# Two-layer transformer with attention, convolution, Fourier mixing and squared-ReLU MLP

A Trainium2 kernel in raw Bass, and a series of changes to it. Each change is traced through the code, then its result is given.

The kernel keeps a 512 by 1024 activation in `x` as four 128-token tiles and runs two layers on it, each engine with its own instruction stream and, except for `sync`, which loops over weight blocks, its own layer loop. Weights stream through the two raw slots of `w_raw` and are split into high and low parts in four-slot rings, `w_hi` and `w_lo`, so that `three` can form each product from three matmuls. The vector engine normalises `x` with `centre` and `scale`, the tensor engine transposes the tiles, and the scalar and vector engines split the transposed halves into `h_hi` and `h_lo`. Order between engines comes from semaphores. The count of each one listed in `PER_LAYER` grows by `PER_LAYER[name]` in each layer, and `wait` waits for it at `l * PER_LAYER[name] + n`.

## The inputs

The reference program's inputs, by name, type and shape:

~~~text
x: float32 [1, 512, 1024]
ln_in_g: float32 [1024]
ln_in_b: float32 [1024]
w_in: float32 [2, 1024, 2048]
conv_w: float32 [2, 3, 256]
sink: float32 [2, 4]
qn_g: float32 [2, 64]
kn_g: float32 [2, 64]
grp_g: float32 [2, 1024]
w_out: float32 [2, 1024, 1024]
ln1_g: float32 [2, 1024]
ln1_b: float32 [2, 1024]
w1: float32 [2, 1024, 4096]
w2: float32 [2, 4096, 1024]
ln2_g: float32 [2, 1024]
ln2_b: float32 [2, 1024]
~~~

## The kernel

This version passes the check below. Parts that the changes do not touch are left out, as marked.

~~~python
import math
from contextlib import ExitStack
import numpy as np
import concourse.bass as bass
from concourse import mybir
F32 = mybir.dt.float32
F32R = mybir.dt.float32r
ALU = mybir.AluOpType
ACT = mybir.ActivationFunctionType
AX_X = mybir.AxisListType.X
P = 128
D_MODEL = 1024
SEQ = 512
DEPTH = 2
HEAD_DIM = 64
GROUP = 256
D_FF = 4 * D_MODEL
WINDOW = 128
GRID_W = 64
AXIS_DIM = HEAD_DIM // 2
ROPE_THETA = 10000.0
LN_EPS = 1e-5
RMS_EPS = 1e-6
ALPHA = (2 * DEPTH) ** 0.25
A_HEADS = 4
TOK = SEQ // P
KT = D_MODEL // P
BANK = 512
BLOCK = 2048
RAW = 2
RING = 4
IN_BLOCKS = 2 * D_MODEL // (BLOCK // KT)
OUT_BLOCKS = 4
CHUNKS = 4
CHUNK_BLOCKS = 8
MLP0 = IN_BLOCKS + OUT_BLOCKS
BLOCKS = MLP0 + CHUNKS * CHUNK_BLOCKS
MLP_G0 = 48
CHUNK_G = 16
QK = GROUP + P
QK_HEADS = QK // HEAD_DIM
UNITS = 32
HALF = SEQ // 2 + 1
COL_CONV, COL_GRP, COL_SINK = 0, 6, 10
N_COLS = 14
PER_LAYER = dict(
    w_hi=BLOCKS, w_lo=BLOCKS, products=MLP_G0 + CHUNKS * CHUNK_G,
    turned=4 * TOK, h_hi=4 * TOK, h_lo=4 * TOK,
    stats=16, moments=8, var_ready=8, rstd=8, centred=8, normed=8, rows=32,
    param=32, head_gain=16,
    qk_gain=TOK, qk_square=TOK, dv_copied=TOK, qk_sum=TOK, qk_eps=TOK, qk_rstd=1, qk_unit=TOK,
    rope_cos=TOK, rope_sin=2 * TOK, qk_roped=TOK, tk_copied=TOK, aq_hi=2, aq_lo=2, bu_copied=2,
    conv_step=8, conv_out=2, group_square=4, square_added=2, square_sum=2,
    mix_hi=12, mix_lo=12, square_mean=10, group_rstd=10,
    qk_turned=4, k_hi=2, k_lo=2, dq_copied=2, dq_hi=2, dq_lo=2, freq=2, freq_copied=2, mixed=2, sine_copied=2, fourier_step=4, fourier_out=2,
    scores=UNITS, biased=16, row_max=UNITS, neg_max=UNITS, sink_exp=16, probs=UNITS, denom=4,
    inv_denom=8, head_out=8, out_square=8, out_gained=8, mix_turned=8, prob_turned=UNITS, prob_copied=UNITS, attended=UNITS,
    added=4 * 8 + CHUNKS * 8, relu=32, hidden_square=32, hidden_hi=32, hidden_lo=32,
)
def head_of(j, kv):
    return 2 * kv + j
def unit(u):
    qb, j, kv = (u % 16) // 4, (u // 2) % 2, u % 2
    if u >= 16:
        return True, j, kv, qb, 0, TOK
    return False, j, kv, qb, max(0, qb - 1), min(TOK, qb + 2)
STAGES = 3
TURN_LAG, VALUE_LAG = 1, 1
STEPS = UNITS + VALUE_LAG
def quad_scaled_in(step):
    q, rest = divmod(step - VALUE_LAG - 3, 4)
    return q if rest == 0 and q >= 0 else None
def quad_turned_in(step):
    return quad_scaled_in(step - 1)
def w_items(g, t0=0, t1=TOK):
    return [("w", g, t, n) for t in range(t0, t1) for n in range(2)]
SIDE_STEPS = {-1: [("s", 0)], 0: w_items(0, 0, 1), 4: [("s", 1)],
# ... lines 78 to 82 left out
SIDE = sum((SIDE_STEPS[_step] for _step in sorted(SIDE_STEPS)), [])
FIRST_OF = {}
for _step in sorted(SIDE_STEPS):
    FIRST_OF[_step] = sum(len(SIDE_STEPS[_s]) for _s in SIDE_STEPS if _s < _step)
TAIL = len(SIDE)
SIDE += w_items(3, 3, 4) + [("t", t, half) for t in (2, 3) for half in range(2)]
NORM_AT = {24: 0, 28: 1}
def sides_of(step):
    return range(FIRST_OF[step], FIRST_OF[step] + len(SIDE_STEPS[step])) if step in SIDE_STEPS else ()
def kind_before(k, kind):
    return sum(s[0] == kind for s in SIDE[:k])
def adds_before(k):
    return kind_before(k, "w")
def last_add(k):
    return max([adds_before(i) + 1 for i in range(k) if SIDE[i][0] == "w" and SIDE[i][2:] == SIDE[k][2:]], default=0)
def build(nc, x_in, w_in, cols_in, rows_in, qk_gain_in, head_gain_in, rope_in, dist_in, dft_in, head_dft_in, ident_in, out):
    ctx = ExitStack()
    with ctx:
        sems = {}
        def sem(name):
            sems[name] = ctx.enter_context(nc.semaphore(name))
            return sems[name]
        base = (nc.sbuf_base + 31) // 32 * 32
        top = [base]
        def place(name, shape, dt=F32, at=None):
            size = 4 * math.prod(shape[1:])
            offset = top[0] if at is None else at
            t = nc.alloc_sbuf_tensor_at(name, list(shape), dt, offset=offset)
            if at is None:
                top[0] += (size + 31) // 32 * 32
                assert top[0] <= nc.sbuf_usable_end, (name, top[0])
            return t, offset
# ... lines 115 to 125 left out
        def share(name, shape, dt=F32):
            t, _ = place(name, shape, dt, at=rest[0])
            rest[0] += 4 * math.prod(shape[1:])
            assert rest[0] <= at_hid + 2 * 4 * KT * SEQ
            return t
# ... lines 131 to 182 left out
        bank = [ctx.enter_context(nc.psum_tensor(f"bank{i}", [P, BANK], F32)) for i in range(8)]
# ... lines 184 to 192 left out
        def at_(l, name, n):
            return l * PER_LAYER[name] + n
        def wait(eng, l, name, n):
            eng.wait_ge(sems[name], at_(l, name, n))
        def turn_bank(which, t, half):
            return bank[6 + SIDE.index(("t", t, half)) % 2 if which else 4 + 2 * (t % 2) + half]
        def turned_half(which, t, half):
            place_in_h = (slice(None), slice(4 * half, 4 * half + 4), slice(t * P, (t + 1) * P))
            return turn_bank(which, t, half)[:].rearrange("p (c n) -> p c n", c=4), place_in_h
        def turned_quad(q):
            src = bank[4 + q % 2][:, GROUP:].rearrange("p (c n) -> p c n", c=2)
            g, t = 2 + q // 4, q % 4
            return src, (slice(None), slice(2 * g, 2 * g + 2), slice(t * P, (t + 1) * P))
        def chunk_bank(g, last):
            return bank[(g + 4) % 8 if last else g]
        block = ctx.enter_context(nc.Block())
        @block.sync
        def _(sp):
            def load_weights(b):
                sp.dma_start(w_raw[:, b, :], w_in[b]).then_inc(w_landed[b], 16)
            def load_tile(t):
                sp.dma_start(x[:, t, :], x_in[t]).then_inc(x_landed[t], 16)
            load_tile(0)
            load_weights(0)
            sp.wait_ge(x_landed[0], 16)
            load_tile(1)
            load_weights(1)
            load_tile(2)
            load_tile(3)
            sp.dma_start(rope[:], rope_in).then_inc(const_landed, 16)
            sp.dma_start(dist[:], dist_in).then_inc(const_landed, 16)
            sp.dma_start(dft[:], dft_in).then_inc(const_landed, 16)
            sp.dma_start(head_dft[:], head_dft_in).then_inc(const_landed, 16)
            with sp.Fori(1, DEPTH * BLOCKS // RAW) as i:
                for s in range(RAW):
                    sp.wait_ge(sems["w_lo"], i * RAW + (s + 1 - RAW))
                    sp.dma_start(w_raw[:, s, :], w_in[bass.ds(i * RAW + s, 1)].rearrange("a p n -> p (a n)")).then_inc(w_landed[s], 16)
            for t in range(TOK):
                sp.wait_ge(sems["normed"], DEPTH * PER_LAYER["normed"] + t + 1)
                sp.dma_start(out[t], x[:, t, :]).then_inc(out_written, 16)
            sp.wait_ge(out_written, 16 * TOK)
        @block.tensor
        def _(pe):
            pe.wait_ge(ident_landed, 16)
            pe.wait_ge(const_set, 2)
            def three(dst, s_hi, s_lo, m_hi, m_lo, first, last):
                pe.matmul(dst, s_hi, m_hi, start=first, stop=False)
                pe.matmul(dst, s_hi, m_lo, start=False, stop=False)
                return pe.matmul(dst, s_lo, m_hi, start=False, stop=last)
            def turn_half(l, which, t, half):
                for c in range(4):
                    ct = 4 * half + c
                    last = pe.transpose(turn_bank(which, t, half)[:, c * P:(c + 1) * P], x[:, t, ct * P:(ct + 1) * P], ident[:])
                last.then_inc(sems["turned"], 1)
            def turn(l, t):
                wait(pe, l, "normed", t + 1)
                if t >= 2:
                    wait(pe, l, "h_lo", 2 * (t - 2) + 2)
                turn_half(l, 0, t, 0)
                turn_half(l, 0, t, 1)
            def w_cols(b, kt, width, c0, n):
                o = kt * width + c0
                return w_hi[:, b % RING, o:o + n], w_lo[:, b % RING, o:o + n]
            def block_ready(l, b):
                wait(pe, l, "w_lo", b + 1)
            def keep_warm(n):
                for _ in range(n):
                    pe.transpose(bank[0][:, 0:P], ident[:], ident[:])
# ... lines 261 to 263 left out
            with pe.Fori(0, DEPTH) as l:
# ... lines 265 to 282 left out
                for m in range(8):
# ... lines 284 to 294 left out
                    last.then_inc(sems["products"], 1)
                wait(pe, l, "aq_lo", 2)
                wait(pe, l, "bu_copied", 2)
                for j in range(4):
# ... lines 299 to 311 left out
                def side(k):
                    item = SIDE[k]
                    b = bank[6 + k % 2]
                    if k >= 2:
                        before = SIDE[k - 2][0]
                        if before == "s":
                            wait(pe, l, "square_mean", kind_before(k - 2, "s") + 1)
                        elif before == "w":
                            wait(pe, l, "added", adds_before(k - 2) + 1)
                        else:
                            wait(pe, l, "h_lo", 8 + kind_before(k - 2, "t") + 1)
                    if item[0] == "s":
                        g = item[1]
                        wait(pe, l, "square_added", g + 1)
                        if g == 0:
                            wait(pe, l, "conv_out", 2)
                        for t in range(TOK):
                            last = pe.matmul(b[:, t:t + 1], sqg[:, 0, t * P:(t + 1) * P], ones[:], start=True, stop=True)
                        last.then_inc(sems["square_sum"], 1)
                    elif item[0] == "w":
                        _, g, t, n = item
                        if (t, n) == (0, 0):
                            block_ready(l, IN_BLOCKS + g)
                        if g < 2:
                            wait(pe, l, "mix_lo", 2 * g + 2)
                        else:
                            wait(pe, l, "mix_lo", 4 + 4 * (g - 2) + t + 1)
                        for j in range(2):
                            c = 2 * g + j
                            last = three(b[:], mix_hi[:, c, t * P:(t + 1) * P], mix_lo[:, c, t * P:(t + 1) * P],
                                         *w_cols(IN_BLOCKS + g, j, D_MODEL, n * BANK, BANK), j == 0, j == 1)
                        last.then_inc(sems["products"], 1)
                    else:
                        _, t, half = item
                        wait(pe, l, "normed", TOK + t + 1)
                        turn_half(l, 1, t, half)
                side(0)
                for ct in range(2):
                    wait(pe, l, "freq_copied", ct + 1)
                    pe.matmul(bank[4 + ct][:, 0:HALF], head_dft[:, 0, :], freq[:, ct, 0:HALF], start=True, stop=True)
                    pe.matmul(bank[4 + ct][:, HALF:SEQ], head_dft[:, 1, :], freq[:, ct, HALF:SEQ],
                              start=True, stop=True).then_inc(sems["mixed"], 1)
                def turn_quad(q):
                    wait(pe, l, "out_gained", q + 1)
                    for j in range(2):
                        last = pe.transpose(bank[4 + q % 2][:, GROUP + j * P:GROUP + (j + 1) * P],
                                            head_gained[:, q % 2, j * P:(j + 1) * P], ident[:])
                    last.then_inc(sems["mix_turned"], 1)
                for s in range(STEPS):
                    if s < UNITS:
                        in_d, j, kv, qb, k0, k1 = unit(s)
                        if s == 0:
                            wait(pe, l, "k_lo", 2)
                        if s == 16:
                            wait(pe, l, "dq_lo", 2)
# ... lines 367 to 402 left out
                def hidden(b, m, kt, t0, t1, first, last):
                    s_hi, s_lo = w_cols(b, kt, 2 * P, (m % 2) * P, P)
                    c = slice(t0 * P, t1 * P)
                    return three(bank[m][:, c], s_hi, s_lo, h_hi[:, kt, c], h_lo[:, kt, c], first, last)
                def rest_of_chunk(c, last_chunk):
                    def ready(i):
                        pe.wait_ge(sems["w_lo"], l * BLOCKS + c * CHUNK_BLOCKS + (MLP0 + i + 1))
                    for m in range(4, 8):
                        if m % 2 == 0:
# ... lines 412 to 430 left out
                def hidden_early(m):
                    if m % 2 == 0:
                        block_ready(l, MLP0 + m // 2)
                    for kt in range(KT):
                        if m == 0 and kt == KT // 2:
                            turn_quad(7)
                        hidden(m // 2, m, kt, 0, 2, kt == 0, kt == KT - 1)
# ... lines 438 to 454 left out
                def chunk(c, last_chunk):
                    pe.wait_ge(sems["added"], l * PER_LAYER["added"] + c * 8 + (32 - 4))
                    for kt in range(KT):
                        for m in range(4):
                            if kt == 0 and m % 2 == 0:
                                pe.wait_ge(sems["w_lo"], l * BLOCKS + c * CHUNK_BLOCKS + (MLP0 + m // 2 + 1))
                            last = hidden(m // 2, m, kt, 0, TOK, kt == 0, kt == KT - 1)
                            if kt == KT - 1:
                                last.then_inc(sems["products"], 1)
                    pe.wait_ge(sems["added"], l * PER_LAYER["added"] + c * 8 + 32)
                    rest_of_chunk(c, last_chunk)
                with pe.Fori(1, CHUNKS - 1) as c:
# ... lines 467 to 469 left out
        def _(act):
            act.dma_start(ident[:], ident_in).then_inc(ident_landed, 16)
            def split(l, b, released=None):
                act.wait_ge(w_landed[b % RAW], l * (16 * BLOCKS // RAW) + 16 * (b // RAW + 1))
                if released is not None:
                    wait(act, l, "products", released)
                act.copy(w_hi[:, b % RING, :], w_raw[:, b % RAW, :]).then_inc(sems["w_hi"], 1)
            def stream_high(l, which, t, half):
                wait(act, l, "turned", 8 * which + 2 * t + half + 1)
                src, dst = turned_half(which, t, half)
                act.copy(h_hi[dst], src).then_inc(sems["h_hi"], 1)
            def split_in_chunk(l, c, i, released):
                b = MLP0 + i
                act.wait_ge(w_landed[b % RAW], l * (16 * BLOCKS // RAW) + c * (16 * CHUNK_BLOCKS // RAW) + 16 * (b // RAW + 1))
                act.wait_ge(sems["products"], l * PER_LAYER["products"] + c * CHUNK_G + (MLP_G0 + released))
                act.copy(w_hi[:, b % RING, :], w_raw[:, b % RAW, :]).then_inc(sems["w_hi"], 1)
            act.wait_ge(const_set, 2)
# ... lines 487 to 491 left out
            with act.Fori(0, DEPTH) as l:
# ... lines 493 to 520 left out
                def square(j, src):
                    act.activation(sqg[:, j, :], src, ACT.Square).then_inc(sems["group_square"], 1)
                def mix_high(g, j, src):
                    c = 2 * g + j
                    act.activation(mix_hi[:, c, :], src, ACT.Copy, scale=cols[:, COL_GRP + c:COL_GRP + c + 1]).then_inc(sems["mix_hi"], 1)
# ... lines 526 to 541 left out
                def square_head_out(q):
                    wait(act, l, "head_out", q + 1)
                    if q >= 1:
                        wait(act, l, "out_square", q)
                    act.activation(head_square[:], head_out[:, q % 2, :], ACT.Square,
                                   accum_out=head_ss[:, q % 2:q % 2 + 1]).then_inc(sems["out_square"], 1)
                def mix_high_quad(q):
                    wait(act, l, "mix_turned", q + 1)
                    src, dst = turned_quad(q)
                    act.copy(mix_hi[dst], src).then_inc(sems["mix_hi"], 1)
                def side(k):
                    if SIDE[k][0] == "t":
                        stream_high(l, 1, SIDE[k][1], SIDE[k][2])
                def split_half(b, half, released):
                    if half == 0:
                        act.wait_ge(w_landed[b % RAW], l * (16 * BLOCKS // RAW) + 16 * (b // RAW + 1))
                        wait(act, l, "products", released)
                    c = slice(half * BLOCK // 2, (half + 1) * BLOCK // 2)
                    done = act.copy(w_hi[:, b % RING, c], w_raw[:, b % RAW, c])
                    if half == 1:
                        done.then_inc(sems["w_hi"], 1)
                for s in range(STEPS):
# ... lines 564 to 572 left out
                    if s < UNITS:
# ... lines 574 to 578 left out
                        if in_d:
                            wait(act, l, "prob_turned", s - STAGES + 1)
                            act.activation(stage[:, s % STAGES, 0:n], bank[s % 2][:, 0:n], ACT.Exp, bias=bias,
                                           scale=HEAD_DIM ** -0.5, accum_out=p_sum[:, quad, i:i + 1]).then_inc(sems["probs"], 1)
                        else:
                            head = head_of(j, kv)
# ... lines 585 to 611 left out
                def chunk(c, before_second_half):
                    split_in_chunk(l, c, 2, 0)
                    split_in_chunk(l, c, 3, 0)
                    for m in range(8):
                        act.wait_ge(sems["products"], l * PER_LAYER["products"] + c * CHUNK_G + (MLP_G0 + m + 1))
                        if m >= 2:
                            act.wait_ge(sems["hidden_square"], l * 32 + c * KT + (m - 1))
# ... lines 619 to 631 left out
                    def next_chunk():
                        split_in_chunk(l, c, 8, 12)
                        split_in_chunk(l, c, 9, 12)
# ... lines 635 to 642 left out
        def _(dve):
            dve.memset(ones[:], 1.0).then_inc(const_set, 1)
            dve.memset(half_neg[:], -0.5).then_inc(const_set, 1)
            def split(l, b):
                wait(dve, l, "w_hi", b + 1)
                dve.tensor_tensor(w_lo[:, b % RING, :], w_raw[:, b % RAW, :], w_hi[:, b % RING, :].bitcast(F32),
                                  ALU.subtract).then_inc(sems["w_lo"], 1)
            def split_in_chunk(l, c, i):
                b = MLP0 + i
                dve.wait_ge(sems["w_hi"], l * BLOCKS + c * CHUNK_BLOCKS + (b + 1))
                dve.tensor_tensor(w_lo[:, b % RING, :], w_raw[:, b % RAW, :], w_hi[:, b % RING, :].bitcast(F32),
                                  ALU.subtract).then_inc(sems["w_lo"], 1)
            def row_stats(t, n):
                dve.bn_stats(bn[:, t, n, :], x[:, t, n * BANK:(n + 1) * BANK]).then_inc(sems["stats"], 1)
            def variance(k, t, stats_done):
                counted = dve.to_reg(8 * k + stats_done)
                dve.wait_ge(x_landed[t], 16)
                dve.wait_ge(sems["stats"], counted)
                dve.bn_aggr(moments[:, t, :], bn[:, t, :, :].rearrange("p a b -> p (a b)")).then_inc(sems["moments"], 1)
                dve.wait_ge(sems["moments"], 4 * k + (t + 1))
                eps = LN_EPS / ALPHA ** 2 if not isinstance(k, int) or k else LN_EPS
                dve.tensor_scalar(var_eps[:, t:t + 1], moments[:, t, 1:2], eps, None, ALU.add).then_inc(sems["var_ready"], 1)
            def centre(k, t):
                dve.wait_ge(sems["moments"], 4 * k + (t + 1))
                dve.wait_ge(sems["rows"], 16 * k + 16)
                dve.scalar_tensor_tensor(out=x[:, t, :], in0=x[:, t, :], scalar=moments[:, t, 0:1], in1=rows[:, 0:D_MODEL],
                                         op0=ALU.subtract, op1=ALU.mult).then_inc(sems["centred"], 1)
            def scale(k, t):
                dve.wait_ge(sems["rstd"], 4 * k + (t + 1))
                dve.wait_ge(sems["centred"], 4 * k + (t + 1))
                dve.scalar_tensor_tensor(out=x[:, t, :], in0=x[:, t, :], scalar=rstd[:, t:t + 1], in1=rows[:, D_MODEL:],
                                         op0=ALU.mult, op1=ALU.add).then_inc(sems["normed"], 1)
            def normalise(k, t):
                centre(k, t)
                scale(k, t)
            def low_half(l, which, t, half):
                wait(dve, l, "h_hi", 8 * which + 2 * t + half + 1)
                src, dst = turned_half(which, t, half)
                dve.tensor_tensor(h_lo[dst], src, h_hi[dst].bitcast(F32), ALU.subtract).then_inc(sems["h_lo"], 1)
            def stream_low(l, which, t):
                low_half(l, which, t, 0)
                low_half(l, which, t, 1)
            def input_stats(t):
                dve.wait_ge(x_landed[t], 16)
                row_stats(t, 0)
                row_stats(t, 1)
                variance(0, t, 2 * t + 2)
            input_stats(0)
            normalise(0, 0)
            input_stats(1)
            stream_low(0, 0, 0)
            normalise(0, 1)
            dve.wait_ge(sems["w_lo"], 1)
            split(0, 1)
            stream_low(0, 0, 1)
            input_stats(2)
            normalise(0, 2)
            input_stats(3)
            stream_low(0, 0, 2)
            normalise(0, 3)
            with dve.Fori(0, DEPTH) as l:
                dve.wait_ge(sems["param"], l * 32 + 32)
                stream_low(l, 0, 3)
                split(l, 2)
                split(l, 3)
                for t in range(TOK):
                    wait(dve, l, "products", t + 1)
                    wait(dve, l, "qk_square", t + 1)
                    wait(dve, l, "dv_copied", t + 1)
                    dve.tensor_tensor(qkr[:, t, :], bank[t][:, 0:QK], qk_gain[:], ALU.mult).then_inc(sems["qk_gain"], 1)
                    dve.tensor_reduce(qk_ss[:, t, :], sqd[:, t % 2, :].rearrange("p (h d) -> p h d", h=QK_HEADS), AX_X, ALU.add)\
                       .then_inc(sems["qk_sum"], 1)
                    wait(dve, l, "qk_sum", t + 1)
                    dve.tensor_scalar(qk_ss[:, t, :], qk_ss[:, t, :], 1.0 / HEAD_DIM, RMS_EPS, ALU.mult, ALU.add)\
                       .then_inc(sems["qk_eps"], 1)
# ... lines 718 to 721 left out
                for t in range(TOK):
                    heads = qkr[:, t, :].rearrange("p (h d) -> p h d", h=QK_HEADS)
                    dve.tensor_tensor(heads, heads, qk_r[:, t, :].unsqueeze(2).to_broadcast([P, QK_HEADS, HEAD_DIM]),
                                      ALU.mult).then_inc(sems["qk_unit"], 1)
                for t in range(TOK):
                    heads = qkr[:, t, :].rearrange("p (h d) -> p h d", h=QK_HEADS)
# ... lines 728 to 730 left out
                    dve.tensor_tensor(rope_a[:].rearrange("p (h d) -> p h d", h=QK_HEADS), heads,
                                      rope[:, 0:1, t, :].to_broadcast([P, QK_HEADS, HEAD_DIM]), ALU.mult).then_inc(sems["rope_cos"], 1)
                    m = AXIS_DIM // 2
                    quarters = qkr[:, t, :].rearrange("p (h f m) -> p h f m", h=2 * QK_HEADS, f=2)
                    turned = rope_b[:].rearrange("p (h f m) -> p h f m", h=2 * QK_HEADS, f=2)
                    for f in range(2):
                        sines = rope[:, 1, t, :].rearrange("p (a f m) -> p a f m", a=2, f=2)[:, :, f, :]
                        for_heads = sines.unsqueeze(1).to_broadcast([P, QK_HEADS, 2, m])
                        src = quarters[:, :, 1 - f, :].rearrange("p (h a) m -> p h a m", a=2)
                        dst = turned[:, :, f, :].rearrange("p (h a) m -> p h a m", a=2)
                        dve.tensor_tensor(dst, src, for_heads, ALU.mult).then_inc(sems["rope_sin"], 1)
                    wait(dve, l, "rope_cos", t + 1)
                    wait(dve, l, "rope_sin", 2 * t + 2)
                    dve.tensor_tensor(qkr[:, t, :], rope_a[:], rope_b[:], ALU.add).then_inc(sems["qk_roped"], 1)
                split(l, 6)
                split(l, 7)
                for j in range(2):
                    wait(dve, l, "aq_hi", j + 1)
                    dve.scalar_tensor_tensor(out=aq_lo[:, j, :], in0=bank[j][:], scalar=HEAD_DIM ** -0.5, in1=aq_hi[:, j, :].bitcast(F32),
                                             op0=ALU.mult, op1=ALU.subtract).then_inc(sems["aq_lo"], 1)
                split(l, 8)
                split(l, 9)
                for j in range(2):
                    wait(dve, l, "products", 12 + j + 1)
                    wait(dve, l, "bu_copied", j + 1)
                    z, o = bz[:, j, :], bo[:, j, :]
                    tap = [cols[:, COL_CONV + 2 * i + j:COL_CONV + 2 * i + j + 1] for i in range(3)]
                    dve.tensor_tensor(z, bank[4 + j][:], z, ALU.mult).then_inc(sems["conv_step"], 1)
                    wait(dve, l, "conv_step", 4 * j + 1)
                    dve.tensor_scalar(o, z, tap[1], None, ALU.mult).then_inc(sems["conv_step"], 1)
                    wait(dve, l, "conv_step", 4 * j + 2)
                    dve.scalar_tensor_tensor(out=o[:, 1:SEQ], in0=z[:, 0:SEQ - 1], scalar=tap[0], in1=o[:, 1:SEQ],
                                             op0=ALU.mult, op1=ALU.add).then_inc(sems["conv_step"], 1)
                    wait(dve, l, "conv_step", 4 * j + 3)
                    dve.scalar_tensor_tensor(out=o[:, 0:SEQ - 1], in0=z[:, 1:SEQ], scalar=tap[2], in1=o[:, 0:SEQ - 1],
                                             op0=ALU.mult, op1=ALU.add).then_inc(sems["conv_step"], 1)
                split(l, 10)
                for j in range(2):
                    wait(dve, l, "products", 14 + j + 1)
                    wait(dve, l, "conv_step", 4 * j + 4)
                    dve.tensor_tensor(bo[:, j, :], bank[6 + j][:], bo[:, j, :], ALU.mult).then_inc(sems["conv_out"], 1)
                for j in range(2):
                    wait(dve, l, "k_hi", j + 1)
                    dve.tensor_tensor(keys_lo[:, j, :], bank[2 + j][:], (dk_hi, ak_hi)[j][:].bitcast(F32), ALU.subtract)\
                       .then_inc(sems["k_lo"], 1)
                split(l, 11)
                def mix_low(g, j, src):
                    c = 2 * g + j
                    wait(dve, l, "mix_hi", c + 1)
                    dve.scalar_tensor_tensor(out=mix_lo[:, c, :], in0=src, scalar=cols[:, COL_GRP + c:COL_GRP + c + 1],
                                             in1=mix_hi[:, c, :].bitcast(F32), op0=ALU.mult, op1=ALU.subtract).then_inc(sems["mix_lo"], 1)
                def mean_square(dst, src, done):
                    dve.tensor_scalar(dst, src, ALPHA ** 2 / GROUP, ALPHA ** 2 * RMS_EPS, ALU.mult, ALU.add).then_inc(sems["square_mean"], 1)
                def scale_quad(q):
                    b = q % 2
                    wait(dve, l, "attended", 4 * q + 4)
                    total = p_sum[:, b, :]
                    if q < 4:
                        dve.tensor_tensor(den[:, b, :], p_sum[:, b, :], sink_e[:, b, :], ALU.add).then_inc(sems["denom"], 1)
                        wait(dve, l, "denom", q + 1)
                        total = den[:, b, :]
# ... lines 792 to 796 left out
                    dve.tensor_tensor(head_out[:, b, :].rearrange("p (h d) -> p h d", h=4),
                                      bank[4 + b][:, 0:GROUP].rearrange("p (h d) -> p h d", h=4),
                                      inv[:, b, :].unsqueeze(2).to_broadcast([P, 4, HEAD_DIM]), ALU.mult).then_inc(sems["head_out"], 1)
                def mix_low_quad(q):
                    g, t = 2 + q // 4, q % 4
                    wait(dve, l, "out_square", q + 1)
                    mean_square(mean_sq[:, g, t:t + 1], head_ss[:, q % 2:q % 2 + 1], q)
                    wait(dve, l, "mix_hi", 4 + q + 1)
                    src, dst = turned_quad(q)
                    dve.tensor_tensor(mix_lo[dst], src, mix_hi[dst].bitcast(F32), ALU.subtract).then_inc(sems["mix_lo"], 1)
                mix_low(0, 0, bo[:, 0, :])
                mix_low(0, 1, bo[:, 1, :])
                def side(k):
                    item = SIDE[k]
                    b = bank[6 + k % 2]
                    if item[0] == "s":
                        g = item[1]
                        wait(dve, l, "square_sum", g + 1)
                        mean_square(mean_sq[:, g, :], b[:, 0:TOK], g)
                    elif item[0] == "w":
                        _, g, t, n = item
                        wait(dve, l, "products", 16 + adds_before(k) + 1)
                        if n == 0:
                            wait(dve, l, "group_rstd", g + 1 if g < 2 else 2 + 4 * (g - 2) + t + 1)
                        if last_add(k):
                            wait(dve, l, "added", last_add(k))
                        xs = x[:, t, n * BANK:(n + 1) * BANK]
                        dve.scalar_tensor_tensor(out=xs, in0=b[:], scalar=group_r[:, g, t:t + 1], in1=xs, op0=ALU.mult, op1=ALU.add)\
                           .then_inc(sems["added"], 1)
                        if g == 3:
                            wait(dve, l, "added", adds_before(k) + 1)
                            row_stats(t, n)
                            if n == 1:
                                variance(2 * l + 1, t, 2 * t + 2)
                    else:
                        low_half(l, 1, item[1], item[2])
                side(0)
                for ct in range(2):
                    wait(dve, l, "sine_copied", ct + 1)
                    cosine, o = bank[4 + ct], co[:, ct, :]
                    dve.tensor_tensor(o[:, 1:HALF - 1], cosine[:, 1:HALF - 1], sine[:, ct, :], ALU.subtract).then_inc(sems["fourier_step"], 1)
                    dve.tensor_tensor(o[:, SEQ - 1:HALF - 1:-1], cosine[:, 1:HALF - 1], sine[:, ct, :], ALU.add).then_inc(sems["fourier_step"], 1)
                    dve.tensor_copy(o[:, 0:HALF:HALF - 1], cosine[:, 0:HALF:HALF - 1]).then_inc(sems["fourier_out"], 1)
                for s in range(STEPS):
                    if s < UNITS:
# ... lines 842 to 847 left out
                        if not in_d:
# ... lines 849 to 852 left out
                            dve.scalar_tensor_tensor(out=stage[:, s % STAGES, 0:n], in0=dist[:, d0:d0 + n], scalar=2.0 ** (-8.0 * (head + 1) / A_HEADS),
                                                     in1=bank[s % 2][:, 0:n], op0=ALU.mult, op1=ALU.add).then_inc(sems["biased"], 1)
                            wait(dve, l, "biased", s + 1)
                            dve.reduce_max(mx[:, sl], stage[:, s % STAGES, 0:n], AX_X).then_inc(sems["row_max"], 1)
                            wait(dve, l, "row_max", s + 1)
                            dve.tensor_scalar(neg_mx[:, sl], mx[:, sl], cols[:, COL_SINK + head:COL_SINK + head + 1], -1.0,
                                              ALU.max, ALU.mult).then_inc(sems["neg_max"], 1)
                        else:
                            dve.reduce_max(mx[:, sl], bank[s % 2][:, 0:n], AX_X).then_inc(sems["row_max"], 1)
                            wait(dve, l, "row_max", s + 1)
                            dve.tensor_scalar(neg_mx[:, sl], mx[:, sl], -HEAD_DIM ** -0.5, None, ALU.mult).then_inc(sems["neg_max"], 1)
                    for k in sides_of(s):
                        side(k)
# ... lines 866 to 883 left out
                scale(2 * l + 1, 3)
                wait(dve, l, "w_lo", 14)
                side(TAIL + 4)
                side(TAIL + 5)
                def chunk(c, last):
                    split_in_chunk(l, c, 2)
                    split_in_chunk(l, c, 3)
                    for m in range(9):
                        if m < 8:
# ... lines 893 to 895 left out
                            r = stage[:, m % 2, :]
                            dve.tensor_tensor(y[:, m % 2, :], r, r, ALU.mult).then_inc(sems["hidden_square"], 1)
                        if m >= 1:
                            i = m - 1
# ... lines 900 to 910 left out
                    for g in range(8):
                        n, t = g // 4, g % 4
                        dve.wait_ge(sems["products"], l * PER_LAYER["products"] + c * CHUNK_G + (MLP_G0 + 8 + g + 1))
                        if g == 0:
                            dve.wait_ge(sems["added"], l * PER_LAYER["added"] + c * 8 + 32)
                        xs = x[:, t, n * BANK:(n + 1) * BANK]
                        dve.tensor_tensor(xs, chunk_bank(g, last)[:], xs, ALU.add).then_inc(sems["added"], 1)
                        if g == 3 and not last:
                            split_in_chunk(l, c, 8)
# ... lines 920 to 933 left out
                    chunk(c, False)
                chunk(CHUNKS - 1, True)
                with dve.If(l < DEPTH - 1):
                    stream_low(l + 1, 0, 1)
                    stream_low(l + 1, 0, 2)
        @block.gpsimd
        def _(pool):
            def load_params(l):
                pool.dma_start(cols[:], cols_in[bass.ds(l, 1)].rearrange("a p n -> p (a n)")).then_inc(sems["param"], 16)
                pool.dma_start(qk_gain[:], qk_gain_in[bass.ds(l, 1)].to_broadcast([P, QK])).then_inc(sems["param"], 16)
            def load_rows(k):
                if not isinstance(k, int):
                    pool.wait_ge(sems["normed"], 4 * k)
                pool.dma_start(rows[:], rows_in[bass.ds(k, 1)].to_broadcast([P, 2 * D_MODEL])).then_inc(sems["rows"], 16)
            def power(dst, src, n):
                return pool.tensor_tensor(dst, src, half_neg[:, 0:n], ALU.pow)
            def layer_norm_rstd(k, t0=0, t1=TOK):
                for t in range(t0, t1):
                    pool.wait_ge(sems["var_ready"], 4 * k + (t + 1))
                    power(rstd[:, t:t + 1], var_eps[:, t:t + 1], 1).then_inc(sems["rstd"], 1)
            def split_low(l, b):
                wait(pool, l, "w_hi", b + 1)
                pool.tensor_tensor(w_lo[:, b % RING, :], w_raw[:, b % RAW, :], w_hi[:, b % RING, :].bitcast(F32),
                                   ALU.subtract).then_inc(sems["w_lo"], 1)
            load_rows(0)
            load_params(0)
            pool.wait_ge(const_set, 2)
            layer_norm_rstd(0, 0, 1)
            split_low(0, 0)
            layer_norm_rstd(0, 1)
            with pool.Fori(0, DEPTH) as l:
                wait(pool, l, "qk_eps", TOK)
                power(qk_r[:].rearrange("p t h -> p (t h)"), qk_ss[:].rearrange("p t h -> p (t h)"), TOK * QK_HEADS)\
                    .then_inc(sems["qk_rstd"], 1)
                wait(pool, l, "conv_step", 8)
                pool.dma_start(head_gain[:].rearrange("p g n -> p (g n)"), head_gain_in[bass.ds(l, 1)].to_broadcast([P, 2 * GROUP]))\
                    .then_inc(sems["head_gain"], 16)
                for g in range(2):
                    wait(pool, l, "group_square", 2 * g + 2)
                    pool.tensor_tensor(sqg[:, 0, :], sqg[:, 0, :], sqg[:, 1, :], ALU.add).then_inc(sems["square_added"], 1)
                    wait(pool, l, "square_mean", g + 1)
                    power(group_r[:, g, :], mean_sq[:, g, :], TOK).then_inc(sems["group_rstd"], 1)
                wait(pool, l, "head_gain", 16)
                for q in range(8):
                    g, t = q // 4, q % 4
                    if q >= 5:
                        layer_norm_rstd(2 * l + 1, q - 5, q - 4)
                    wait(pool, l, "head_out", q + 1)
                    if q >= 2:
                        wait(pool, l, "mix_turned", q - 1)
                    pool.tensor_tensor(head_gained[:, q % 2, :], head_out[:, q % 2, :], head_gain[:, g, :], ALU.mult)\
                        .then_inc(sems["out_gained"], 1)
                    wait(pool, l, "square_mean", 2 + q + 1)
                    power(group_r[:, 2 + g, t:t + 1], mean_sq[:, 2 + g, t:t + 1], 1).then_inc(sems["group_rstd"], 1)
                    if q == 0:
                        for j in range(2):
                            wait(pool, l, "dq_hi", j + 1)
                            pool.tensor_tensor(dq_lo[:, j, :], dq[:, j, :], dq_hi[:, j, :].bitcast(F32), ALU.subtract).then_inc(sems["dq_lo"], 1)
                    if q == 2:
                        split_low(l, 12)
# ... lines 994 to 1001 left out
def lay_out(x, ln_in_g, ln_in_b, w_in, conv_w, sink, qn_g, kn_g, grp_g, w_out, ln1_g, ln1_b, w1, w2, ln2_g, ln2_b):
# ... lines 1003 to 1008 left out
    def columns(name, n, perm=None):
        return order[name] + (np.arange(n) if perm is None else perm)
    def tiles(w, n_rows, width):
        return w.reshape(n_rows, P, width).transpose(1, 0, 2).reshape(P, n_rows * width)
# ... lines 1013 to 1045 left out
    qk_gain = np.stack([np.concatenate([np.tile(a["qn_g"][l], 4), np.tile(a["kn_g"][l], 2)])
# ... lines 1047 to 1071 left out
def kernel(**inputs):
    import concourse.bacc as bacc
    from concourse.bass_utils import run_bass_kernel_spmd
    nc = bacc.Bacc("TRN2", target_bir_lowering=False, num_devices=1)
    arrays, args = {}, []
    for name, array in lay_out(**inputs).items():
        arrays[f"in_{name}"] = np.ascontiguousarray(array)
        args.append(nc.dram_tensor(f"in_{name}", array.shape, mybir.dt.from_np(array.dtype), kind="ExternalInput").ap())
    out = nc.dram_tensor("out_h", (TOK, P, D_MODEL), F32, kind="ExternalOutput").ap()
    build(nc, *args, out)
    result = run_bass_kernel_spmd(nc, [arrays], core_ids=[0])
    return result.results[0]["out_h"].reshape(1, SEQ, D_MODEL)
~~~

## The check

Each version is built for the chip and then run in the instruction-level simulator with its race detector on. The run must end, and the outputs must be finite and agree with the reference within bounds. A version can fail by a data race (a PSUM bank conflict among them), a semaphore race, a deadlock, NaN or inf, wrong values, a read of memory that it has not written, or a refusal by the build. The simulator fills memory that was never written with NaN and refuses most reads of bytes that still belong to an earlier tile.

## Change 1, to the kernel above

~~~diff
--- before.py
+++ after.py
@@ -46,7 +46,7 @@
 PER_LAYER = dict(
     w_hi=BLOCKS, w_lo=BLOCKS, products=MLP_G0 + CHUNKS * CHUNK_G,
     turned=4 * TOK, h_hi=4 * TOK, h_lo=4 * TOK,
-    stats=16, moments=8, var_ready=8, rstd=8, centred=8, normed=8, rows=32,
+    stats=16, moments=8, var_ready=8, rstd=8, centred=8, normed=16, rows=32,
     param=32, head_gain=16,
     qk_gain=TOK, qk_square=TOK, dv_copied=TOK, qk_sum=TOK, qk_eps=TOK, qk_rstd=1, qk_unit=TOK,
     rope_cos=TOK, rope_sin=2 * TOK, qk_roped=TOK, tk_copied=TOK, aq_hi=2, aq_lo=2, bu_copied=2,
@@ -228,9 +228,11 @@
                     sp.wait_ge(sems["w_lo"], i * RAW + (s + 1 - RAW))
                     sp.dma_start(w_raw[:, s, :], w_in[bass.ds(i * RAW + s, 1)].rearrange("a p n -> p (a n)")).then_inc(w_landed[s], 16)
             for t in range(TOK):
-                sp.wait_ge(sems["normed"], DEPTH * PER_LAYER["normed"] + t + 1)
-                sp.dma_start(out[t], x[:, t, :]).then_inc(out_written, 16)
-            sp.wait_ge(out_written, 16 * TOK)
+                for half in range(2):
+                    sp.wait_ge(sems["normed"], DEPTH * PER_LAYER["normed"] + 2 * t + half + 1)
+                    c = slice(half * BANK, (half + 1) * BANK)
+                    sp.dma_start(out[t, :, c], x[:, t, c]).then_inc(out_written, 16)
+            sp.wait_ge(out_written, 2 * 16 * TOK)
         @block.tensor
         def _(pe):
             pe.wait_ge(ident_landed, 16)
@@ -240,12 +242,12 @@
                 pe.matmul(dst, s_hi, m_lo, start=False, stop=False)
                 return pe.matmul(dst, s_lo, m_hi, start=False, stop=last)
             def turn_half(l, which, t, half):
+                wait(pe, l, "normed", 2 * TOK * which + 2 * t + half + 1)
                 for c in range(4):
                     ct = 4 * half + c
                     last = pe.transpose(turn_bank(which, t, half)[:, c * P:(c + 1) * P], x[:, t, ct * P:(ct + 1) * P], ident[:])
                 last.then_inc(sems["turned"], 1)
             def turn(l, t):
-                wait(pe, l, "normed", t + 1)
                 if t >= 2:
                     wait(pe, l, "h_lo", 2 * (t - 2) + 2)
                 turn_half(l, 0, t, 0)
@@ -343,7 +345,6 @@
                         last.then_inc(sems["products"], 1)
                     else:
                         _, t, half = item
-                        wait(pe, l, "normed", TOK + t + 1)
                         turn_half(l, 1, t, half)
                 side(0)
                 for ct in range(2):
@@ -670,8 +671,11 @@
             def scale(k, t):
                 dve.wait_ge(sems["rstd"], 4 * k + (t + 1))
                 dve.wait_ge(sems["centred"], 4 * k + (t + 1))
-                dve.scalar_tensor_tensor(out=x[:, t, :], in0=x[:, t, :], scalar=rstd[:, t:t + 1], in1=rows[:, D_MODEL:],
-                                         op0=ALU.mult, op1=ALU.add).then_inc(sems["normed"], 1)
+                for half in range(2):
+                    c = slice(half * BANK, (half + 1) * BANK)
+                    dve.scalar_tensor_tensor(out=x[:, t, c], in0=x[:, t, c], scalar=rstd[:, t:t + 1],
+                                             in1=rows[:, D_MODEL + half * BANK:D_MODEL + (half + 1) * BANK],
+                                             op0=ALU.mult, op1=ALU.add).then_inc(sems["normed"], 1)
             def normalise(k, t):
                 centre(k, t)
                 scale(k, t)
@@ -943,7 +947,7 @@
                 pool.dma_start(qk_gain[:], qk_gain_in[bass.ds(l, 1)].to_broadcast([P, QK])).then_inc(sems["param"], 16)
             def load_rows(k):
                 if not isinstance(k, int):
-                    pool.wait_ge(sems["normed"], 4 * k)
+                    pool.wait_ge(sems["normed"], 8 * k)
                 pool.dma_start(rows[:], rows_in[bass.ds(k, 1)].to_broadcast([P, 2 * D_MODEL])).then_inc(sems["rows"], 16)
             def power(dst, src, n):
                 return pool.tensor_tensor(dst, src, half_neg[:, 0:n], ALU.pow)
~~~

The change splits each `scale` into two column halves that each raise `normed`, doubles that semaphore's per-layer count, and rewrites the shown waits on it and the output stores to work by halves. Two things are to be checked: whether every wait on `normed` names the count at which the data it guards is final, and whether `load_rows` overwrites `rows` only after every half has read it.

`scale` now issues two instructions per tile, on columns 0 to 511 and then 512 to 1023, and each raises `normed`. Four tiles make 8 raises per normalisation, so a half of tile `t` in normalisation `k` is done at `8 * k + 2 * t + half + 1`. `turn_half` waits for `16 * l + 8 * which + 2 * t + half + 1`, where `which` 0 means `k = 2 * l` and `which` 1 means `k = 2 * l + 1`. Its four transposes read exactly that half's 512 columns. The stores wait for `32 + 2 * t + half + 1`, the count for `k = 4`, and 8 stores of 16 make the final 128. Each wait names the raise that finishes its columns.

Normalisations 0 to `k - 1` raise `normed` `8 * k` times together. Normalisation `k` cannot add to that count early, because `centre` waits for `rows` at `16 * k + 16`, which needs this very load. Each `scale` also waits for `centred` of its tile. At `8 * k` every `centre` and both halves of every `scale` have therefore read `rows`, and the DMA overwrites nothing still in use.

Verdict: it passes the check.

Result: the version passed the check.

## Change 2, to the kernel above

~~~diff
--- before.py
+++ after.py
@@ -670,8 +670,11 @@
             def scale(k, t):
                 dve.wait_ge(sems["rstd"], 4 * k + (t + 1))
                 dve.wait_ge(sems["centred"], 4 * k + (t + 1))
-                dve.scalar_tensor_tensor(out=x[:, t, :], in0=x[:, t, :], scalar=rstd[:, t:t + 1], in1=rows[:, D_MODEL:],
-                                         op0=ALU.mult, op1=ALU.add).then_inc(sems["normed"], 1)
+                for half in range(2):
+                    c = slice(half * BANK, (half + 1) * BANK)
+                    dve.scalar_tensor_tensor(out=x[:, t, c], in0=x[:, t, c], scalar=rstd[:, t:t + 1],
+                                             in1=rows[:, D_MODEL + half * BANK:D_MODEL + (half + 1) * BANK],
+                                             op0=ALU.mult, op1=ALU.add).then_inc(sems["normed"], 1)
             def normalise(k, t):
                 centre(k, t)
                 scale(k, t)
~~~

The change splits the instruction in `scale` into two column halves, each of which raises `normed` by one, and leaves `PER_LAYER` and all waits as they are. Two things are to be checked: whether a wait for `t + 1` on `normed` implies that all of `x[:, t, :]` is normalised, and whether the wait for `4 * k` in `load_rows` implies that `rows` has been read for the last time.

`PER_LAYER` keeps `normed=8`, so in layer 0 `turn` waits for `t + 1`, which is 1 for tile 0. `normalise(0, 0)` calls `scale(0, 0)`, which writes columns 0 to 511 of `x[:, 0, :]` and raises `normed` to 1, then writes columns 512 to 1023 and raises it to 2. The tensor engine leaves its wait at 1. `turn_half(l, 0, t, 0)` reads the finished half, and `turn_half(l, 0, t, 1)` goes straight on to columns 512 to 1023, transposing them into bank 5. Those reads are unordered against the second `scale` instruction, which rewrites the same columns in place.

Each normalisation now raises `normed` 8 times. In `load_rows` the wait for `k = 2` is `4 * 2`, and normalisation 0 alone supplies those 8, so it says nothing about the reads of `rows` in normalisation 1. That is a second fault. It lies after layer 0's attention, whereas tile 0 is transposed before layer 0's products, so the read of half-normalised `x` is met first.

Verdict: it fails with a data race.

Result: the version failed with a data race.

~~~text
RaceCondition: Single-core race (core 0)
READ(x_49) without proper synchronization with prior op WRITE(x_49) which is DVE instruction #9, but this READ is only synchronized with DVE instructions through #8.
Prior Instruction I-3990 : DVE TensorScalarPtr out=[dt.float32@x_49_set+512:[[4096, 128], [1, 512]]] in=[dt.float32@x_49_set+512:[[4096, 128], [1, 512]], dt.float32@rstd_99_set:[[4, 128], [1, 1]], dt.float32@rows_84_set+1536:[[2048, 128], [1, 512]]] op0=AluOpType.mult reverse0=False op1=AluOpType.add reverse1=False apply_transpose=False is_tensor_scalar_addr=False is_scalar_tensor_tensor=True is_tensor_tensor_scan=False negate_second_output=False  update:S[normed]++1
[cut]
~~~

## Change 3, on top of change 1

~~~diff
--- before.py
+++ after.py
@@ -228,11 +228,9 @@
                     sp.wait_ge(sems["w_lo"], i * RAW + (s + 1 - RAW))
                     sp.dma_start(w_raw[:, s, :], w_in[bass.ds(i * RAW + s, 1)].rearrange("a p n -> p (a n)")).then_inc(w_landed[s], 16)
             for t in range(TOK):
-                for half in range(2):
-                    sp.wait_ge(sems["normed"], DEPTH * PER_LAYER["normed"] + 2 * t + half + 1)
-                    c = slice(half * BANK, (half + 1) * BANK)
-                    sp.dma_start(out[t, :, c], x[:, t, c]).then_inc(out_written, 16)
-            sp.wait_ge(out_written, 2 * 16 * TOK)
+                sp.wait_ge(sems["normed"], DEPTH * PER_LAYER["normed"] + t + 1)
+                sp.dma_start(out[t], x[:, t, :]).then_inc(out_written, 16)
+            sp.wait_ge(out_written, 16 * TOK)
         @block.tensor
         def _(pe):
             pe.wait_ge(ident_landed, 16)
@@ -248,6 +246,7 @@
                     last = pe.transpose(turn_bank(which, t, half)[:, c * P:(c + 1) * P], x[:, t, ct * P:(ct + 1) * P], ident[:])
                 last.then_inc(sems["turned"], 1)
             def turn(l, t):
+                wait(pe, l, "normed", t + 1)
                 if t >= 2:
                     wait(pe, l, "h_lo", 2 * (t - 2) + 2)
                 turn_half(l, 0, t, 0)
~~~

The change returns the output to one store per tile, waiting on `normed` for `t + 1` past the layers' total, and adds a `t + 1` wait in `turn`. Two things are to be checked: whether both halves of `x[:, t, :]` are final when `out[t]` is stored, and whether `turn_half` still transposes a half only after `scale` has written it.

In the version it starts from, `scale` raises `normed` once per half, first for columns 0 to 511 and then for columns 512 to 1023. A normalisation makes 8 raises, so normalisations 0 to 3 bring the count to 32, and the last one, `k = 4`, runs from 33 to 40. The store of tile 0 waits for `DEPTH * PER_LAYER["normed"] + t + 1`, which is `2 * 16 + 1`, or 33. That is a single raise of the last normalisation: one half of one tile. The DMA then reads all 1024 columns of `x[:, 0, :]`, while the second `scale` instruction still has columns 512 to 1023 to write. The store of tile 1 waits for 34, two raises, which finish only one tile.

In `turn`, the added wait is for `16 * l + t + 1`. `turn_half` keeps its own for `16 * l + 2 * t + half + 1` when `which` is 0, which is never smaller, and transposes only that half's 512 columns. That order holds. The stores do not: `out[t]` is read from `x` with a half still being written.

Verdict: it fails with a data race.

Result: the version failed with a data race.

~~~text
RaceCondition: Single-core race (core 0)
READ(x_49) without proper synchronization with prior op WRITE(x_49) which is DVE instruction #840, but this READ is only synchronized with DVE instructions through #839. The current op is SDMA packets on HWDGE queue of SP (qSPDynamicHW) engines 0,1,2,3,4,5,6,7,8,9,10,11,12,13,14,15 (#96 on engine 0).
Prior Instruction I-5368 : DVE TensorScalarPtr out=[dt.float32@x_49_set+512:[[4096, 128], [1, 512]]] in=[dt.float32@x_49_set+512:[[4096, 128], [1, 512]], dt.float32@rstd_99_set:[[4, 128], [1, 1]], dt.float32@rows_84_set+1536:[[2048, 128], [1, 512]]] op0=AluOpType.mult reverse0=False op1=AluOpType.add reverse1=False apply_transpose=False is_tensor_scalar_addr=False is_scalar_tensor_tensor=True is_tensor_tensor_scan=False negate_second_output=False  update:S[normed]++1
[cut]
~~~

## Change 4, on top of change 1

~~~diff
--- before.py
+++ after.py
@@ -947,7 +947,7 @@
                 pool.dma_start(qk_gain[:], qk_gain_in[bass.ds(l, 1)].to_broadcast([P, QK])).then_inc(sems["param"], 16)
             def load_rows(k):
                 if not isinstance(k, int):
-                    pool.wait_ge(sems["normed"], 8 * k)
+                    pool.wait_ge(sems["normed"], 4 * k)
                 pool.dma_start(rows[:], rows_in[bass.ds(k, 1)].to_broadcast([P, 2 * D_MODEL])).then_inc(sems["rows"], 16)
             def power(dst, src, n):
                 return pool.tensor_tensor(dst, src, half_neg[:, 0:n], ALU.pow)
~~~

The change lowers the wait on `normed` in `load_rows` from `8 * k` to `4 * k`, while `scale` still raises that semaphore twice per tile. Two things are to be checked: whether this wait, with those `gpsimd` passed earlier, places the DMA into `rows` after the previous normalisation's last read, and whether `centre` and `scale` for `k` read only the rows loaded for `k`.

`scale` raises `normed` twice for each of four tiles, 8 per normalisation. `rows=32` means two loads per layer, so layer 0 loads `k` 1 and 2. For `k = 2` the wait `4 * k` is 8, which normalisation 0 alone has supplied. The waits in the `q` loop do not reach normalisation 1's reads for tile 3: its last raise of `group_rstd`, the tenth, is the one that the `w` item of `g` 3, tile 3 needs. Only behind that item come `variance`, `centre` and `scale` of normalisation 1 for tile 3. `layer_norm_rstd` waits for `var_ready`, which `variance` raises, and `centre(1, 3)` follows `variance` because it needs its `moments`. All these waits can be met with `centre(1, 3)` still to read `rows`.

`centre(1, 3)` waits for `rows` at 32, which only bounds the loads from below. It reads `rows[:, 0:D_MODEL]`, and `scale(1, 3)` reads the upper 1024 columns. The DMA for `k = 2` rewrites all 2048 meanwhile, so normalisation 1 can take rows that belong to normalisation 2, in a write unordered with its reads.

Verdict: it fails with a data race.

Result: the version failed with a data race.

~~~text
RaceCondition: Single-core race (core 0)
WRITE(rows_84) without proper synchronization with prior op READ(rows_84) which is DVE instruction #285, but this WRITE is only synchronized with DVE instructions through #284. The current op is SDMA packets on SWDGE queue 0 (qPoolDynamic) engines 0,1,2,3,4,5,6,7,8,9,10,11,12,13,14,15 (#7 on engine 0).
[cut]
~~~
